# Two-layer convolution, MLP and gated-embedding trunk with a final norm

A Trainium2 kernel in raw Bass, and a series of changes to it. Each change is traced through the code, then its result is given.

The kernel runs two layers on 256 tokens: a gated depthwise convolution in the first and a short convolution in the second, each followed by a squared-ReLU MLP and a gated embedding, with a norm at the end. SP streams weight blocks of 512 columns into `raw`; ACT copies each eighth of a block into the F32R tensor `whi`, DVE writes the remainder to `wlo`, and PE multiplies the split operands into pairs of PSUM banks. While one block is being split, ACT and DVE process the product of the block before it. They add the residual or apply the activation, and transpose the result through the DRAM tensor `staged` into `xt`, the source of the next operand. Everything is ordered by counted semaphores such as `hi_ready`, `lo_ready`, `half_used`, `acc_free`, `res_ready` and `tr_ready`, and several buffers reuse the space of earlier phases.

## The inputs

The reference program's inputs, by name, type and shape:

~~~text
x: float32 [1, 256, 2048]
p: float32 [2, 1, 256, 256]
norm_mix: float32 [2, 2048]
norm_mlp: float32 [2, 2048]
norm_ple: float32 [2, 2048]
cf_w_pw1: float32 [1, 2048, 4096]
cf_b_pw1: float32 [1, 4096]
cf_w_dw: float32 [1, 31, 2048]
cf_b_dw: float32 [1, 2048]
cf_norm: float32 [1, 2048]
cf_w_pw2: float32 [1, 2048, 2048]
cf_b_pw2: float32 [1, 2048]
sc_w_in: float32 [1, 2048, 6144]
sc_w_conv: float32 [1, 3, 2048]
sc_w_out: float32 [1, 2048, 2048]
mlp_w1: float32 [2, 2048, 8192]
mlp_w2: float32 [2, 8192, 2048]
ple_w_proj: float32 [2, 256, 2048]
ple_w_gate: float32 [2, 2048, 2048]
norm_final: float32 [2048]
~~~

## The kernel

This version passes the check below. Parts that the changes do not touch are left out, as marked.

~~~python
from contextlib import ExitStack
import concourse.bass as bass
from concourse import mybir
F32 = mybir.dt.float32
F32R = mybir.dt.float32r
ALU = mybir.AluOpType
ACT = mybir.ActivationFunctionType
AX = mybir.AxisListType
P = 128
EPS = 1e-6
NB = 512
KC = 16
HALVES = 8
TILES = 4
BLOCKS = 4
SLOTS = 4
FIELDS = ("b", "a", "T", "x", "o", "t", "xh", "s", "hd")
class Place:
    def __init__(self, n):
        self.b, self.a, self.T, self.x, self.o, self.t, self.xh, self.s, self.hd = (n[f] for f in FIELDS)
    def counts(self):
        return dict(zip(FIELDS, (self.b, self.a, self.T, self.x, self.o, self.t, self.xh, self.s, self.hd)))
class Unit(Place):
    def __init__(self, kind, at, per):
        super().__init__(at)
        self.kind, self.per = kind, dict(per)
    def shifted(self, by, rounds):
        n = self.counts()
        return Unit(self.kind, {f: n[f] + rounds * by[f] if by[f] else n[f] for f in FIELDS}, self.per)
class Result(Place):
    def __init__(self, unit, j):
        n, per = unit.counts(), unit.per
        super().__init__({f: n[f] + per[f] * j if f in per else n[f] for f in FIELDS})
        self.kind, self.j, self.pair = unit.kind, j, j % 2
        self.transposed = "T" in per
class Steps:
    def __init__(self, engine, sem):
        self.engine, self.sem, self.n, self.emitted = engine, sem, 0, 0
    def mark(self, instruction):
        instruction.then_inc(self.sem, 1)
        self.n = self.n + 1
        self.emitted += 1
        return self.n
    def wait(self, n=None):
        self.engine.wait_ge(self.sem, self.n if n is None else n)
    def loop(self, i, start, per):
        self.kept = (self.n, self.emitted, start, per)
        if per:
            self.n = self.n + (i - start) * per
    def end(self, stop):
        n, emitted, start, per = self.kept
        assert self.emitted - emitted == per, (self.emitted - emitted, per)
        self.n = n + (stop - start) * per
def trunk(nc, t_in, out):
    x, p = t_in["x"], t_in["p"]
    _, SEQ, D = x.shape
    DEPTH, _, _, PLE = p.shape
    WA = t_in["cf_w_dw"].shape[1]
    WB = t_in["sc_w_conv"].shape[1]
    assert SEQ == 2 * P and D == KC * P == BLOCKS * NB and DEPTH == 2 and PLE == 2 * P
    GROUPS = t_in["mlp_w1"].shape[2] // D
    PAD = WA - 1
    UNITS = 8
    UC = 2 * P
    CHUNKS = 2 * UNITS
    RPG = P // KC
    ROW_DW, ROW_BDW, ROW_CFN = 0, 4 * RPG, 4 * RPG + 1
    ROW_MIX, ROW_MLP, ROW_PLE, ROW_SC = 4 * RPG + 2, 4 * RPG + 4, 4 * RPG + 6, 5 * RPG
    ROW_BV = ROW_SC + WB
    ROW_BG = ROW_BV + 1
    NROWS = ROW_BG + 1
    ROW_LOADS = 10
    SHARE = 3 * D // 8
    Q = P // TILES
    staged = nc.dram_tensor("staged", [P, 2 * NB], F32).ap()
    staged_rows = staged.rearrange("(f j) (k n) -> f (j k) n", j=TILES, n=P)
    at = dict(b=1, a=HALVES, T=1, x=0, o=0, t=0, xh=UNITS, s=BLOCKS, hd=0)
    def place(kind, per, blocks=BLOCKS):
        u = Unit(kind, at, dict(per, b=1, a=1))
        for f in FIELDS:
            n = u.per.get(f, 0)
            at[f] += n * BLOCKS if f not in "ba" else blocks
        return u
    RES = dict(T=1, x=1, o=1, t=1, xh=4, s=1)
    pw2 = place("pw2", RES)
    HID = dict(T=1, x=1, o=1, t=1, xh=1, hd=1)
    def place_mlp():
        up, down = [], []
        up.append(place("hidden", HID))
        for g in range(GROUPS):
            down_after = g < GROUPS - 1
            down.append(place("add" if down_after else "mlp_out", {} if down_after else RES))
            if down_after:
                up.append(place("hidden", HID))
        return up, down
    mlp = [place_mlp()]
    gate = [place("gate", RES)]
    win = Unit("win", at, dict(b=3, a=3, T=2, x=1, t=2, xh=1))
    for f, n in dict(b=3, a=3, T=2, x=1, t=2, xh=1).items():
        at[f] += n * BLOCKS
    wout = place("w_out", RES)
    mlp.append(place_mlp())
    gate.append(place("gate_last", dict(t=1, s=1)))
    NORM_CONV, NORM_MLP, NORM_PLE, NORM_WIN, NORM_FINAL = 1, (2, 5), (3, 6), 4, 7
    def distance(u, v):
        return {f: v.counts()[f] - u.counts()[f] for f in FIELDS}
    ctx = ExitStack()
    with ctx:
        def sb(name, shape, dt=F32):
            return ctx.enter_context(nc.sbuf_tensor(name, shape, dt))
        def sem(name):
            return ctx.enter_context(nc.semaphore(name))
        h = sb("h", [P, 2, D])
        raw = sb("raw", [P, TILES, 4, NB])
        front = ExitStack()
        def early(name, shape):
            return front.enter_context(nc.sbuf_tensor(name, shape, F32))
        xT = early("xT", [P, KC, 2 * P])
        conv = early("conv", [P, KC, 2 * P])
        raw2 = early("raw2", [P, TILES, 4, NB])
        wproj = early("wproj", [P, DEPTH, 2, D])
        front.close()
        X = [(sb("a_hi", [P, KC, 2 * P], F32R), sb("a_lo", [P, KC, 2 * P], F32R))]
        whi = sb("whi", [P, SLOTS, 2, NB], F32R)
        wlo = sb("wlo", [P, SLOTS, 2, NB], F32R)
        X.append((sb("b_hi", [P, KC, 2 * P], F32R), sb("b_lo", [P, KC, 2 * P], F32R)))
        late_hi, late_lo = (X[0][i][:, :, :].rearrange("p (e c h) n -> p e c (h n)", c=2, h=2) for i in range(2))
        rings = [raw, raw2]
        emb = sb("emb", [P, DEPTH, 2, D])
        rows = emb[:, 0, 0, 0:6 * P].rearrange("p (g n) -> p g n", n=P)
        gains = emb[:, 0, 0, :]
        vpad = sb("vpad", [P, 4, PAD + 2 * P])
        res = sb("res", [P, 2, NB])
        work = sb("work", [P, 4, NB])
        zb = work[:, 0:2, :]
        val = work[:, 2:4, :]
        bias2 = emb[:, 1, 1, :]
        prows = sb("prows", [P, DEPTH, 2, PLE])
        ones_rb = sb("ones_rb", [P, P + 2 * P])
        pT = sb("pT", [P, 2 * DEPTH, 2 * P])
        turned = prows[:, :, :, :].rearrange("p l m n -> p (l m n)").rearrange("p (k t) -> p k t", t=Q)
        xt = pT[:, :, :].rearrange("p c n -> p (c n)")
        xt_cols = xt.rearrange("p (m c n) -> p c m n", m=2, c=4)
        vec_rows = sb("vec_rows", [P, NROWS * KC])
        vec = vec_rows[:, :].rearrange("p (r c) -> p c r", c=KC)
        sq_sum = sb("sq_sum", [P, 2 * P])
        ident = sb("ident", [P, P])
        ss = sb("ss", [P, 2, BLOCKS])
        rinv = sb("rinv", [P, 2])
        mean = sb("mean", [P, 2])
        fin = sb("fin", [P, 2])
        fin_t = sb("fin_t", [P, 2])
        table_t = sb("table_t", [P, 3])
        odd = sb("odd", [P, 2 * P])
        table = sb("table", [P, 2 + 2 * BLOCKS])
        root = sb("root", [P, 2])
        ones = ones_rb[:, 0:P]
        rb = ones_rb[:, P:3 * P]
        sig = zb.rearrange("p m (c n) -> p (m c) n", n=2 * P)
        sq = val.rearrange("p m (c n) -> p (m c) n", n=2 * P)
        y3 = zb.rearrange("p m (c n) -> p (m c) n", n=2 * P)
        rb_parts = res[:, 0, 0:2 * P], res[:, 1, 0:2 * P]
        acc = ctx.enter_context(nc.psum_tensor("acc", [P, 6, NB], F32))
        tp = ctx.enter_context(nc.psum_tensor("tp", [P, 4, 2 * P], F32))
        def x_banks(j):
            return tp if j == BLOCKS - 1 else acc[:, 2 * j:2 * j + 2, :].rearrange("p a (c n) -> p (a c) n", n=2 * P)
        junk, junk2 = (tp[:, 2 * i:2 * i + 2, :].rearrange("p c n -> p (c n)") for i in range(2))
        ssb = tp[:, 2, :]
        vec_banks = [acc[:, b, :] for b in range(2)]
        diag = work[:, 0, 0:2 * P].rearrange("p (m q) -> p m q", m=2)
        rinv_banks = acc[:, 2, 0:2 * P]
        def emb_pair(e):
            return acc[:, 2 * (e % 3):2 * (e % 3) + 2, :]
# ... lines 174 to 178 left out
        ss_act, ss_dve = sem("ss_act"), sem("ss_dve")
        relu_ready, sq_half, biased = sem("relu_ready"), sem("sq_half"), sem("biased")
        gate_done, val_done, sigm_ready, glu_done = (
            sem("gate_done"), sem("val_done"), sem("sigm_ready"), sem("glu_done"))
# ... lines 183 to 187 left out
        tr_ready, staged_ready, xt_ready = sem("tr_ready"), sem("staged_ready"), sem("xt_ready")
        xhi_ready, y_ready = sem("xhi_ready"), sem("y_ready")
        ss_ready, junk_written = sem("ss_ready"), sem("junk_written")
        vpad_ready, conv_dve = sem("vpad_ready"), sem("conv_dve")
# ... lines 192 to 203 left out
        block = ctx.enter_context(nc.Block())
        def cols(j):
            return bass.ds(j * NB, NB)
        def by_halves(operand):
            return operand.rearrange("p k (m n) -> p k m n", m=2)
        def xtok(j):
            return x[0, :, j * NB:(j + 1) * NB].rearrange("(m q) n -> q m n", q=P)
        @block.sync
        def _(sp):
            def tile(b, q, src):
                sp.wait_ge(lo_ready, HALVES * b - HALVES + 2 * q + 2)
                nc.sync.dma_start(raw[:, q, :, :], src).then_inc(raw_ready[q], 16)
            def load(b, w, col, row=0, back=None):
                for q in range(TILES):
                    tile(b, q, w[bass.ds(row + q * 4 * P, 4 * P), bass.ds(col, NB)]
                         .rearrange("(c r) n -> r c n", r=P))
                    if q == 0 and back is not None:
                        back()
            def stage(T):
                sp.wait_ge(tr_ready, T + 1)
                for i in range(TILES):
                    nc.sync.dma_start(staged_rows[:, :, i * Q:(i + 1) * Q], turned[i * Q:(i + 1) * Q, :, :]
                                      ).then_inc(staged_ready, 16)
                sp.wait_ge(staged_ready, 64 * T + 64)
            def exchange(r):
                if not r.transposed:
                    return None
                def back():
                    stage(r.T)
                    nc.sync.dma_start(xt, staged).then_inc(xt_ready, 16)
                return back
            def load_unit(unit, w, before, col=0, row=0):
                for j in range(2):
                    back = None if before is None else exchange(Result(before, BLOCKS - 2 + j))
                    load(unit.b + j, w, j * NB + col, row, back)
                with sp.Fori(2, BLOCKS) as j:
                    load(unit.b + j, w, j * NB + col, row, exchange(Result(unit, j - 2)))
# ... lines 241 to 249 left out
            def stage_product(j):
                stage(win.T + 2 * j)
                for m in range(2):
                    nc.sync.dma_start(vpad[:, :, PAD + m * P:PAD + m * P + P],
                                      staged[:, m * NB:(m + 1) * NB].rearrange("p (c n) -> p c n", n=P)
                                      ).then_inc(vpad_ready, 16)
            def load_win(next_j, product, gated):
                for part, first, back in ((0, D, product), (1, 2 * D, gated), (2, 0, None)):
                    load(win.b - 3 + 3 * next_j + part, t_in["sc_w_in"][0], next_j * NB + first - NB, back=back)
            def gate_turn(j):
                stage(win.T + 2 * j + 1)
                nc.sync.dma_start(xt, staged).then_inc(xt_ready, 16)
            def load_pair(u):
                ring, w = u % 2, t_in["cf_w_pw1"][0]
                for half, ready, col in ((0, gate_w, D + u * UC), (1, val_w, u * UC)):
                    for q in range(TILES):
                        nc.sync.dma_start(rings[ring][:, q, :, half * UC:(half + 1) * UC],
                                          w[q * 4 * P:(q + 1) * 4 * P, col:col + UC]
                                          .rearrange("(c r) n -> r c n", r=P)).then_inc(ready[ring][q], 16)
            nc.sync.sem_inc(staged_ready, 64)
            for j in range(BLOCKS):
                nc.sync.dma_start(h[:, :, j * NB:(j + 1) * NB], xtok(j)).then_inc(x_ready[j], 16)
            load_pair(0)
            load_pair(1)
# ... lines 274 to 300 left out
        def _(pe):
            def transpose_group(parts, dst=tp):
                for c, m, src in parts:
                    last = nc.tensor.transpose(dst[:, c, m * P:(m + 1) * P], src, ident[:, :])
                last.then_inc(tp_done, 1)
            def half(b, e, pair, xhi, xlo, chunks, first, last):
                pe.wait_ge(lo_ready, HALVES * b + e + 1)
                for m in range(2):
# ... lines 309 to 316 left out
            def multiply(b, a, pair, xin, ready=None, each=2):
                xhi, xlo = xin
                if not (isinstance(a, int) and a < 2):
                    pe.wait_ge(acc_free, a - 1)
                for e in range(HALVES):
                    if ready and e % each == 0:
                        pe.wait_ge(ready[0], ready[1] + e // each + 1)
                    half(b, e, pair, xhi, xlo, (2 * e, 2 * e + 1), e == 0, e == HALVES - 1)
            def multiply_unit(unit, xin, ready, each=2):
                multiply(unit.b, unit.a, 0, xin, ready, each)
                with pe.Fori(1, BLOCKS) as j:
                    multiply(unit.b + j, unit.a + j, j % 2, xin)
# ... lines 329 to 338 left out
            def params():
                pe.wait_ge(rows_ready, 16 * ROW_LOADS)
                pe.wait_ge(x_copied_a, 1)
                for g, used in enumerate((P, P, P, (WA % RPG) * KC, P, (NROWS % RPG) * KC)):
                    last = nc.tensor.transpose(vec_banks[g // 4][:, (g % 4) * P:(g % 4) * P + used],
                                               rows[0:used, g, :], ident[0:used, 0:used])
                last.then_inc(vec_ready, 1)
# ... lines 346 to 422 left out
            for e in range(HALVES):
                pe.wait_ge(lo_ready, HALVES * (g1.b + BLOCKS - 1) + (e + 1 if e < SLOTS - 1 else HALVES))
                mm = last_half(0, e)
            mm.then_inc(m_done, 1)
# ... lines 427 to 430 left out
        def _(act):
            def split_hi(b, e):
                if e % 2 == 0:
                    act.wait_ge(raw_ready[e // 2], 16 * b)
                act.wait_ge(half_used, HALVES * b + e + 1 - SLOTS)
                nc.scalar.activation(whi[:, e % SLOTS, :, :],
                                     raw[:, e // 2, 2 * (e % 2):2 * (e % 2) + 2, :],
                                     ACT.Copy).then_inc(hi_ready, 1)
            def squares(n, src, j):
                for m in range(2):
                    if m:
                        act.wait_ge(junk_written, n + 1)
                    elif not (isinstance(n, int) and n == 0):
                        act.wait_ge(ss_ready, n)
                    ins = nc.scalar.activation(junk, src(m), ACT.Square,
                                               accum_out=ss[:, m, bass.ds(j, 1)])
                    ins.then_inc(ss_ready if m else junk_written, 1)
            def process(r):
                if r.kind == "hidden":
                    act.wait_ge(half_used, HALVES * r.b + HALVES)
                    act.wait_ge(acc_free, r.a)
                    act.wait_ge(res_ready, r.t)
                    act.wait_ge(tr_ready, r.T)
                    for m in range(2):
                        relu = nc.scalar.activation(zb[:, m:m + 1, :], acc[:, bass.ds(2 * r.pair + m, 1), :],
                                                    ACT.Relu, scale=rinv[:, m:m + 1])
                        relu.then_inc(relu_ready, 1)
                        act.wait_ge(relu_ready, 2 * r.hd + m + 1)
                        if m:
                            nc.scalar.sem_inc(acc_free, 1)
                        nc.scalar.activation(res[:, m, :], zb[:, m, :], ACT.Square).then_inc((sq_half, res_ready)[m], 1)
                if r.kind in ("gate", "gate_last"):
                    first = 2 if r.kind == "gate" else 2 + BLOCKS
                    nc.scalar.activation(table[:, bass.ds(r.j + first, 1)], ident[:, 0:1], ACT.Sigmoid)
                    act.wait_ge(half_used, HALVES * r.b + HALVES)
                    act.wait_ge(acc_free, r.a)
                    act.wait_ge(res_ready, r.t)
                    for m in range(2):
                        last = nc.scalar.activation(zb[:, m:m + 1, :], acc[:, bass.ds(2 * r.pair + m, 1), :],
                                                    ACT.Sigmoid, scale=rinv[:, m:m + 1])
                    last.then_inc(acc_free, 1)
                if r.kind in ("pw2", "mlp_out", "w_out"):
                    keep(r)
            def keep(r):
                act.wait_ge(res_ready, r.t + 1)
                if r.kind != "gate_last":
                    nc.scalar.activation(h[:, :, cols(r.j)], res[:, :, :], ACT.Copy)
                squares(r.s, lambda m: res[:, m, :], r.j)
            def operand_hi(x, j, dst, gain=None):
                act.wait_ge(xt_ready, 16 * x + 16)
                if gain is None:
                    nc.scalar.activation(by_halves(dst[0])[:, bass.ds(4 * j, 4), :, :], xt_cols,
                                         ACT.Copy).then_inc(xhi_ready, 1)
                    return
                for c in range(4):
                    nc.scalar.activation(
                        by_halves(dst[0])[:, bass.ds(4 * j + c, 1), :, :], xt_cols[:, c:c + 1, :, :], ACT.Copy,
                        scale=vec[:, bass.ds(4 * j + c, 1), gain]).then_inc(xhi_ready, 1)
            def run(b, before=None, after=None, between=None):
                for e in range(HALVES):
                    if e == 3 and before:
                        before()
                    split_hi(b, e)
                    if between:
                        between(e)
                if after:
                    after()
            def take_root(n, src=None, dst=None):
                act.wait_ge(mean_ready, n + 1)
                nc.scalar.activation(root[:, :] if dst is None else dst, mean[:, :] if src is None else src,
                                     ACT.Sqrt).then_inc(root_ready, 1)
            def run_behind(b, r, dst, gain=None, new_norm=None):
                def after():
                    if r.transposed:
                        operand_hi(r.x, r.j, dst, gain)
                def between(e):
                    if e == 6 and new_norm is not None:
                        take_root(new_norm)
                    if e == 4 and r.kind in ("gate", "gate_last"):
                        keep(r)
                run(b, lambda: process(r), after, between=between)
            def run_unit(u, dst, gain, prev, prev_dst, prev_gain, new_norm=None):
                run_behind(u.b, Result(prev, BLOCKS - 1), prev_dst, prev_gain, new_norm)
                with act.Fori(1, BLOCKS) as j:
                    run_behind(u.b + j, Result(u, j - 1), dst, gain)
            def run_mlp(layer, u, prev):
                up, down = mlp[layer]
                hid, gain = X[1 - u], ROW_PLE + layer
                by = distance(up[0], up[1])
                run_unit(up[0], hid, None, prev, X[u], ROW_MLP + layer, NORM_MLP[layer])
# ... lines 521 to 539 left out
            act.wait_ge(const_ready, 3)
            nc.scalar.activation(table[:, 0:1], ident[:, 0:1], ACT.Sqrt)
            def x_square(j, m, square):
                act.wait_ge(x_ready[j], 16)
                nc.scalar.activation(square, h[:, m, j * NB:(j + 1) * NB], ACT.Square,
                                     accum_out=ss[:, m, j:j + 1]).then_inc(ss_act, 1)
            def x_copy(j):
                act.wait_ge(tp_done, j + 1)
                nc.scalar.activation(xT[:, 4 * j:4 * j + 4, :], x_banks(j)[:, :, :], ACT.Copy).then_inc(x_copied_a, 1)
            x_square(0, 0, pT[:, 0:2, :].rearrange("p c n -> p (c n)"))
            x_square(0, 1, work[:, 0, :])
            x_copy(0)
            x_square(1, 0, res[:, 0, :])
# ... lines 553 to 565 left out
            def gate_sigmoid(n):
                act.wait_ge(gate_done, n + 1)
                if n >= 4:
                    act.wait_ge(glu_done, n - 3)
                nc.scalar.activation(sig[:, n % 4, :], acc[:, n % 3, 0:UC], ACT.Sigmoid,
                                     bias=vec[:, n, ROW_BG:ROW_BG + 1]).then_inc(sigm_ready, 1)
            def conv_square(n):
                act.wait_ge(conv_done, n + 1)
                if n >= 4:
                    act.wait_ge(sq_used, n - 3)
                nc.scalar.activation(sq[:, n % 4, :], conv[:, n, :], ACT.Square).then_inc(sq_ready, 1)
            def embedding_out(e):
                act.wait_ge(emb_done, e + 1)
                nc.scalar.activation(emb[:, e // BLOCKS, :, (e % BLOCKS) * NB:(e % BLOCKS + 1) * NB],
                                     emb_pair(e), ACT.Copy).then_inc(acc_free, 1)
# ... lines 581 to 595 left out
            def silu_sigmoid(i):
                act.wait_ge(n_ready, i + 1)
                if i >= 4:
                    act.wait_ge(y_full, i - 3)
                nc.scalar.activation(work[:, i % 4, :], conv[:, 2 * i:2 * i + 2, :].rearrange("p c n -> p (c n)"),
                                     ACT.Sigmoid).then_inc(silu_ready, 1)
            def silu_hi(i):
                act.wait_ge(y_full, i + 1)
                nc.scalar.activation(X[1][0][:, 2 * i:2 * i + 2, :], conv[:, 2 * i:2 * i + 2, :],
                                     ACT.Copy).then_inc(xhi_ready, 1)
            take_root(NORM_CONV, *rb_parts)
            act.wait_ge(biased, BLOCKS)
            embedding_out(4)
            silu_sigmoid(0)
            for i in range(1, UNITS):
# ... lines 611 to 614 left out
                if 3 <= i < UNITS - 1:
                    split_hi(pw2.b, i + 1)
                if i == 4:
                    embedding_out(7)
            silu_hi(UNITS - 1)
            with act.Fori(1, BLOCKS) as j:
                run_behind(pw2.b + j, Result(pw2, j - 1), X[0], ROW_MLP)
            run_mlp(0, 0, pw2)
            run_unit(gate[0], X[1], ROW_MIX + 1, mlp[0][1][-1], X[0], ROW_PLE, NORM_PLE[0])
            def short_out_hi(j):
                act.wait_ge(y3_ready, j + 1)
                nc.scalar.activation(X[0][0][:, bass.ds(4 * j, 4), :], y3, ACT.Copy).then_inc(xhi_ready, 1)
            run_behind(win.b, Result(gate[0], BLOCKS - 1), X[1], ROW_MIX + 1, NORM_WIN)
            run(win.b + 1)
            run(win.b + 2)
# ... lines 630 to 636 left out
            run_mlp(1, 1, wout)
            g1 = gate[1]
            run_behind(g1.b, Result(mlp[1][1][-1], BLOCKS - 1), X[1], ROW_PLE + 1, NORM_PLE[1])
            with act.Fori(1, BLOCKS - 1) as j:
                run_behind(g1.b + j, Result(g1, j - 1), None)
            def late_split_hi(b, e):
                if e % 2 == 0:
                    act.wait_ge(raw_ready[e // 2], 16 * b)
                act.wait_ge(half_used, HALVES * g1.b)
                nc.scalar.activation(late_hi[:, e - SLOTS, :, :],
                                     raw[:, e // 2, 2 * (e % 2):2 * (e % 2) + 2, :],
                                     ACT.Copy).then_inc(hi_ready, 1)
            r = Result(g1, BLOCKS - 2)
            for e in range(SLOTS - 1):
                split_hi(r.b + 1, e)
            for e in range(SLOTS, HALVES):
                late_split_hi(r.b + 1, e)
            split_hi(r.b + 1, SLOTS - 1)
            process(r)
            keep(r)
            last = Result(g1, BLOCKS - 1)
            act.wait_ge(res_ready, last.t)
            for m in range(2):
                act.wait_ge(m_done, m + 1)
                nc.scalar.activation(zb[:, m, :], acc[:, 2 + m, :], ACT.Sigmoid,
                                     scale=rinv[:, m:m + 1]).then_inc(m_sig, 1)
                nc.scalar.activation(table_t[:, m:m + 1], ident[:, 0:1], ACT.Sqrt)
                act.wait_ge(ss_ready, last.s)
                act.wait_ge(m_res, m + 1)
                nc.scalar.activation((junk, junk2)[m], res[:, m, :], ACT.Square,
# ... lines 667 to 669 left out
                if m == 0:
                    nc.scalar.activation(table_t[:, 2:3], ident[:, 0:1], ACT.Sigmoid)
                act.wait_ge(m_norm, m + 1)
                nc.scalar.activation(h[:, m, 0:SHARE], h[:, m, 0:SHARE], ACT.Copy,
                                     scale=fin[:, m:m + 1]).then_inc(out_act, 1)
        @block.vector
        def _(dve):
            steps = Steps(dve, dve_step)
            def split_lo(b, e):
                dve.wait_ge(hi_ready, HALVES * b + e + 1)
                nc.vector.tensor_tensor(wlo[:, e % SLOTS, :, :],
                                        raw[:, e // 2, 2 * (e % 2):2 * (e % 2) + 2, :],
                                        whi[:, e % SLOTS, :, :].bitcast(F32),
                                        ALU.subtract).then_inc(lo_ready, 1)
            def product(b, a):
                dve.wait_ge(half_used, HALVES * b + HALVES)
                if not (isinstance(a, int) and a == 0):
                    dve.wait_ge(acc_free, a)
            def pair_half(pair, m):
                return acc[:, bass.ds(2 * pair + m, 1), :]
            def scaled(dst, pair, bias_row=None):
                for m in range(2):
                    if bias_row is None:
                        last = nc.vector.tensor_scalar(dst[:, m:m + 1, :], pair_half(pair, m),
                                                       rinv[:, m:m + 1], None, ALU.mult)
                    else:
                        last = nc.vector.scalar_tensor_tensor(
                            dst[:, m:m + 1, :], pair_half(pair, m), rinv[:, m:m + 1],
                            bias[:, bias_row:bias_row + 1, :], ALU.mult, ALU.add)
                last.then_inc(acc_free, 1)
            def process(r):
                if r.kind in ("hidden", "gate", "gate_last"):
                    return
                product(r.b, r.a)
                both = acc[:, bass.ds(2 * r.pair, 2), :]
                here = h[:, :, cols(r.j)]
                if r.kind == "add":
                    dve.wait_ge(ss_ready, r.s)
                    nc.vector.tensor_tensor(here, both, here, ALU.add).then_inc(acc_free, 1)
                    return
                dve.wait_ge(tr_ready, r.T)
                dve.wait_ge(ss_ready, r.s)
                nc.vector.tensor_tensor(res[:, :, :], both, here, ALU.add).then_inc(acc_free, 1)
                dve.wait_ge(acc_free, r.a + 1)
                nc.vector.sem_inc(res_ready, 1)
            def add_gated(r):
                dve.wait_ge(acc_free, r.a + 1)
                steps.mark(nc.vector.tensor_tensor(zb, zb, emb[:, 0 if r.kind == "gate" else 1, :, cols(r.j)],
                                                   ALU.mult))
                steps.wait()
                dve.wait_ge(tr_ready, r.T)
                dve.wait_ge(ss_ready, r.s)
                nc.vector.tensor_tensor(res[:, :, :], zb, h[:, :, cols(r.j)], ALU.add).then_inc(res_ready, 1)
                if r.kind == "gate_last":
                    dve.wait_ge(res_ready, r.t + 1)
                    nc.vector.tensor_tensor(h[:, :, cols(r.j)], res[:, :, :],
                                            gains[:, cols(r.j)].unsqueeze(1).to_broadcast([P, 2, NB]), ALU.mult)
            turned_blocks = turned.rearrange("p (j k) t -> p j k t", j=TILES)
            res_blocks = res[:, :, :].rearrange("p m (c f j) -> p j (m c) f", j=TILES, c=4)
            def turn(T, t):
                dve.wait_ge(res_ready, t + 1)
                dve.wait_ge(staged_ready, 64 * T)
                nc.vector.transpose(out=turned_blocks, in_=res_blocks).then_inc(tr_ready, 1)
            def turn_hidden(r):
                dve.wait_ge(staged_ready, 64 * r.T)
                dve.wait_ge(sq_half, r.hd + 1)
                nc.vector.transpose(out=turned_blocks[:, :, 0:4, :], in_=res_blocks[:, :, 0:4, :])
                dve.wait_ge(res_ready, r.t + 1)
                nc.vector.transpose(out=turned_blocks[:, :, 4:8, :], in_=res_blocks[:, :, 4:8, :]).then_inc(tr_ready, 1)
            def operand_lo(xh, j, dst, gain=None):
                if gain is None:
                    dve.wait_ge(xhi_ready, xh + 1)
                    last = nc.vector.tensor_tensor(by_halves(dst[1])[:, bass.ds(4 * j, 4), :, :], xt_cols,
                                                   by_halves(dst[0])[:, bass.ds(4 * j, 4), :, :].bitcast(F32),
                                                   ALU.subtract)
                else:
                    for c in range(4):
                        dve.wait_ge(xhi_ready, xh + c + 1)
                        last = nc.vector.scalar_tensor_tensor(
                            by_halves(dst[1])[:, bass.ds(4 * j + c, 1), :, :], xt_cols[:, c:c + 1, :, :],
                            vec[:, bass.ds(4 * j + c, 1), gain],
                            by_halves(dst[0])[:, bass.ds(4 * j + c, 1), :, :].bitcast(F32), ALU.mult, ALU.subtract)
                last.then_inc(operand_ready, 1)
            def inverse_root(n, total, m, y, t):
                nc.vector.tensor_scalar(m, total, 1.0 / D, EPS, ALU.mult, ALU.add).then_inc(mean_ready, 1)
                dve.wait_ge(root_ready, n + 1)
                steps.mark(nc.vector.reciprocal(y, t))
                steps.wait()
                steps.mark(nc.vector.tensor_tensor(t, y, y, ALU.mult))
                steps.wait()
                steps.mark(nc.vector.scalar_tensor_tensor(t, t, -0.5, m, ALU.mult, ALU.mult))
                steps.wait()
                steps.mark(nc.vector.scalar_tensor_tensor(y, t, 1.5, y, ALU.add, ALU.mult))
                steps.wait()
            def norm(n, groups):
                dve.wait_ge(ss_ready, groups)
                steps.mark(nc.vector.tensor_reduce(rinv[:, :], ss[:, :, :], AX.X, ALU.add))
                steps.wait()
                inverse_root(n, rinv[:, :], mean[:, :], rinv[:, :], root[:, :])
            def run(b, before=None, after=None, between=None):
                for e in range(HALVES):
                    if e == 3 and before:
                        before()
                    split_lo(b, e)
                    if between:
                        between(e)
                if after:
                    after()
            def run_behind(b, r, dst, gain=None, new_norm=None):
                def after():
                    if r.transposed:
                        operand_lo(r.xh, r.j, dst, gain)
                def before():
                    process(r)
                    if r.kind == "gate":
                        add_gated(r)
                    if r.kind == "hidden":
                        turn_hidden(r)
                    elif r.transposed:
                        turn(r.T, r.t)
                def between(e):
                    if e == 3 and r.kind == "gate_last":
                        add_gated(r)
                    if e == 6 and new_norm is not None:
                        norm(*new_norm)
                run(b, before, after, between)
            def run_unit(u, dst, gain, prev, prev_dst, prev_gain, new_norm=None):
                run_behind(u.b, Result(prev, BLOCKS - 1), prev_dst, prev_gain,
                           None if new_norm is None else (new_norm, u.s))
                with dve.Fori(1, BLOCKS) as j:
                    steps.loop(j, 1, 1 if u.kind in ("gate", "gate_last") else 0)
                    run_behind(u.b + j, Result(u, j - 1), dst, gain)
                steps.end(BLOCKS)
            def run_mlp(layer, u, prev):
                up, down = mlp[layer]
                hid, gain = X[1 - u], ROW_PLE + layer
                by = distance(up[0], up[1])
# ... lines 807 to 812 left out
            def x_square(j):
                dve.wait_ge(x_ready[j], 16)
                nc.vector.scalar_tensor_tensor(work[:, j, :], h[:, 1, j * NB:(j + 1) * NB], 1.0,
                                               h[:, 1, j * NB:(j + 1) * NB], ALU.mult, ALU.mult,
                                               accum_out=ss[:, 1, j:j + 1]).then_inc(ss_dve, 1)
            def x_copy(j):
                dve.wait_ge(tp_done, j + 1)
                nc.vector.tensor_copy(xT[:, 4 * j:4 * j + 4, :], x_banks(j)[:, :, :]).then_inc(x_copied_v, 1)
# ... lines 821 to 826 left out
            dve.wait_ge(ss_act, 5)
            norm(0, BLOCKS)
            dve.wait_ge(const_ready, 3)
            for m in range(2):
                last = nc.vector.tensor_scalar(diag[:, m, :], ident[:, :], rinv[:, m:m + 1], None, ALU.mult)
            last.then_inc(diag_ready, 1)
            x_copy(3)
# ... lines 834 to 842 left out
            def glu(n):
                dve.wait_ge(sigm_ready, n + 1)
                dve.wait_ge(val_done, n + 1)
                nc.vector.scalar_tensor_tensor(vpad[:, n % 4, PAD:], acc[:, 3 + n % 3, 0:UC],
                                               vec[:, n, ROW_BV:ROW_BV + 1], sig[:, n % 4, :],
                                               ALU.add, ALU.mult).then_inc(glu_done, 1)
            def taps(n):
                for k in range(WA):
# ... lines 851 to 862 left out
                steps.wait()
                nc.vector.tensor_tensor(conv[:, n, :], conv[:, n, :], odd[:, :], ALU.add).then_inc(conv_done, 1)
            def add_squares(n):
                dve.wait_ge(sq_ready, n + 1)
# ... lines 867 to 885 left out
            dve.wait_ge(sum_done, 1)
            nc.vector.tensor_scalar(part, ssb, 1.0 / D, EPS, ALU.mult, ALU.add).then_inc(mean_ready, 1)
            split_lo(pw2.b, 1)
            dve.wait_ge(root_ready, NORM_CONV + 1)
# ... lines 890 to 897 left out
            def normalise(i):
                dve.wait_ge(conv_done, 2 * i + 2)
                for n in (2 * i, 2 * i + 1):
                    last = nc.vector.scalar_tensor_tensor(conv[:, n, :], conv[:, n, :],
                                                          vec[:, n, ROW_CFN:ROW_CFN + 1], rb,
                                                          ALU.mult, ALU.mult)
                last.then_inc(n_ready, 1)
            def swish(i):
                dve.wait_ge(silu_ready, i + 1)
                g = conv[:, 2 * i:2 * i + 2, :].rearrange("p c n -> p (c n)")
                nc.vector.tensor_tensor(g, g, work[:, i % 4, :], ALU.mult).then_inc(y_full, 1)
            def swish_lo(i):
                dve.wait_ge(xhi_ready, i + 1)
                dve.wait_ge(y_full, i + 1)
                nc.vector.tensor_tensor(X[1][1][:, 2 * i:2 * i + 2, :], conv[:, 2 * i:2 * i + 2, :],
                                        X[1][0][:, 2 * i:2 * i + 2, :].bitcast(F32),
                                        ALU.subtract).then_inc(y_ready, 1)
# ... lines 915 to 923 left out
            swish_lo(UNITS - 1)
            dve.wait_ge(biased, BLOCKS)
            with dve.Fori(1, BLOCKS) as j:
                run_behind(pw2.b + j, Result(pw2, j - 1), X[0], ROW_MLP)
            run_mlp(0, 0, pw2)
            run_unit(gate[0], X[1], ROW_MIX + 1, mlp[0][1][-1], X[0], ROW_PLE, NORM_PLE[0])
            def gate_c(a):
                product(a[0], a[1])
                scaled(val, 0)
# ... lines 933 to 942 left out
            def gate_b(j):
                product(win.b + 3 * j + 2, win.a + 3 * j + 2)
                dve.wait_ge(tr_ready, win.T + 2 * j + 1)
                scaled(res, 2)
                dve.wait_ge(acc_free, win.a + 3 * j + 3)
                nc.vector.sem_inc(res_ready, 1)
                turn(win.T + 2 * j + 1, win.t + 2 * j + 1)
# ... lines 950 to 966 left out
            def short_out(j):
# ... lines 968 to 972 left out
                nc.vector.sem_inc(y3_ready, 1)
                dve.wait_ge(xhi_ready, win.xh + j + 1)
                nc.vector.tensor_tensor(X[0][1][:, bass.ds(4 * j, 4), :], y3,
                                        X[0][0][:, bass.ds(4 * j, 4), :].bitcast(F32),
# ... lines 977 to 997 left out
            def late_split_lo(b, e):
                dve.wait_ge(hi_ready, HALVES * b + e)
                nc.vector.tensor_tensor(late_lo[:, e - SLOTS, :, :],
                                        raw[:, e // 2, 2 * (e % 2):2 * (e % 2) + 2, :],
                                        late_hi[:, e - SLOTS, :, :].bitcast(F32),
                                        ALU.subtract).then_inc(lo_ready, 1)
# ... lines 1004 to 1013 left out
            for m in range(2):
# ... lines 1015 to 1017 left out
                steps.wait()
                nc.vector.tensor_tensor(res[:, m, :], zb[:, m, :], h[:, m, tail], ALU.add).then_inc(m_res, 1)
                dve.wait_ge(m_res, m + 1)
                steps.mark(nc.vector.tensor_tensor(h[:, m, tail], res[:, m, :], gains[:, tail], ALU.mult))
                dve.wait_ge(m_ss, m + 1)
                steps.mark(nc.vector.tensor_reduce(total, ss[:, m, :], AX.X, ALU.add))
                steps.wait()
                nc.vector.tensor_scalar(total, total, 1.0 / D, EPS, ALU.mult, ALU.add).then_inc(m_mean, 1)
                dve.wait_ge(m_root, m + 1)
                steps.mark(nc.vector.reciprocal(y, root[:, m:m + 1]))
# ... lines 1028 to 1038 left out
        def _(pool):
            nc.gpsimd.memset(ident[:, :], 0.0).then_inc(const_ready, 1)
            nc.gpsimd.memset(vpad[:, :, 0:PAD], 0.0).then_inc(const_ready, 1)
            pool.wait_ge(const_ready, 2)
# ... lines 1043 to 1045 left out
            pool.wait_ge(val_done, UNITS)
            nc.gpsimd.dma_start(bias2, t_in["cf_b_pw2"][0].partition_broadcast(P)).then_inc(bias2_ready, 16)
            pool.wait_ge(bias2_ready, 16)
            for j in range(BLOCKS):
                nc.gpsimd.tensor_tensor(h[:, :, cols(j)], h[:, :, cols(j)],
                                        bias2[:, cols(j)].unsqueeze(1).to_broadcast([P, 2, NB]),
                                        ALU.add).then_inc(biased, 1)
_INS = ["x", "p", "norm_mix", "norm_mlp", "norm_ple", "cf_w_pw1", "cf_b_pw1", "cf_w_dw", "cf_b_dw",
        "cf_norm", "cf_w_pw2", "cf_b_pw2", "sc_w_in", "sc_w_conv", "sc_w_out", "mlp_w1", "mlp_w2",
        "ple_w_proj", "ple_w_gate", "norm_final"]
def kernel(**inputs):
# ... lines 1057 to 1062 left out
    for name in _INS:
        a = _np.ascontiguousarray(inputs[name])
        arrays[f"in_{name}"] = a
        args[name] = nc.dram_tensor(f"in_{name}", a.shape, _mybir.dt.from_np(a.dtype), kind="ExternalInput").ap()
    shape = arrays["in_x"].shape
    out = nc.dram_tensor("out_0", shape, _mybir.dt.float32, kind="ExternalOutput").ap()
# ... lines 1069 to 1072 left out
~~~

## The check

Each version is built for the chip and then run in the instruction-level simulator with its race detector on. The run must end, and the outputs must be finite and agree with the reference within bounds. A version can fail by a data race (a PSUM bank conflict among them), a semaphore race, a deadlock, NaN or inf, wrong values, a read of memory that it has not written, or a refusal by the build. The simulator fills memory that was never written with NaN and refuses most reads of bytes that still belong to an earlier tile.

## Change 1, to the kernel above

~~~diff
--- before.py
+++ after.py
@@ -152,7 +152,7 @@
         fin_t = sb("fin_t", [P, 2])
         table_t = sb("table_t", [P, 3])
         odd = sb("odd", [P, 2 * P])
-        table = sb("table", [P, 2 + 2 * BLOCKS])
+        table = sb("table", [P, 2])
         root = sb("root", [P, 2])
         ones = ones_rb[:, 0:P]
         rb = ones_rb[:, P:3 * P]
@@ -460,8 +460,7 @@
                             nc.scalar.sem_inc(acc_free, 1)
                         nc.scalar.activation(res[:, m, :], zb[:, m, :], ACT.Square).then_inc((sq_half, res_ready)[m], 1)
                 if r.kind in ("gate", "gate_last"):
-                    first = 2 if r.kind == "gate" else 2 + BLOCKS
-                    nc.scalar.activation(table[:, bass.ds(r.j + first, 1)], ident[:, 0:1], ACT.Sigmoid)
+                    nc.scalar.activation(table[:, 0:1], ident[:, 0:1], ACT.Sigmoid)
                     act.wait_ge(half_used, HALVES * r.b + HALVES)
                     act.wait_ge(acc_free, r.a)
                     act.wait_ge(res_ready, r.t)
@@ -503,9 +502,9 @@
                 def after():
                     if r.transposed:
                         operand_hi(r.x, r.j, dst, gain)
+                    if new_norm is not None:
+                        take_root(new_norm)
                 def between(e):
-                    if e == 6 and new_norm is not None:
-                        take_root(new_norm)
                     if e == 4 and r.kind in ("gate", "gate_last"):
                         keep(r)
                 run(b, lambda: process(r), after, between=between)
@@ -651,6 +650,7 @@
                 split_hi(r.b + 1, e)
             for e in range(SLOTS, HALVES):
                 late_split_hi(r.b + 1, e)
+            nc.scalar.activation(table[:, 0:1], ident[:, 0:1], ACT.Sigmoid)
             split_hi(r.b + 1, SLOTS - 1)
             process(r)
             keep(r)
@@ -779,6 +779,8 @@
                 def after():
                     if r.transposed:
                         operand_lo(r.xh, r.j, dst, gain)
+                    if new_norm is not None:
+                        norm(*new_norm)
                 def before():
                     process(r)
                     if r.kind == "gate":
@@ -790,8 +792,6 @@
                 def between(e):
                     if e == 3 and r.kind == "gate_last":
                         add_gated(r)
-                    if e == 6 and new_norm is not None:
-                        norm(*new_norm)
                 run(b, before, after, between)
             def run_unit(u, dst, gain, prev, prev_dst, prev_gain, new_norm=None):
                 run_behind(u.b, Result(prev, BLOCKS - 1), prev_dst, prev_gain,
~~~

The change narrows `table`, sends the gates' dummy sigmoids to its first column, adds one more such sigmoid near the end, and moves `norm` and `take_root` into `after`. Two things are to be checked: whether successive writes of `table[:, 0:1]` are ordered, and whether ACT's scaled reads of `rinv` in `process` are ordered after the writes of `norm`.

In a gate's `process(r)` the dummy write precedes two real sigmoids on ACT's strict FIFO queue; the last increments `acc_free`. DVE's `add_gated` waits for `acc_free` at `r.a + 1` before it posts `res_ready`, for which ACT's `keep(r)` waits before the next block. Those writes are ordered. The added one is not: before the dummy in `process(r)` stands only `split_hi`, whose `half_used` wait at 8·`r.b` + 8 concerns earlier blocks. That fault lies in the last unit.

The MLP's norm comes far earlier. It now follows `split_lo(b, 7)`, which posts `lo_ready` 8b + 8. `take_root` waits only for `mean_ready`, posted by the `tensor_scalar`; four more DVE instructions follow, from `reciprocal` to the last `scalar_tensor_tensor`, and these two write `rinv`. In block b + 1 ACT's `process(r)` waits for `half_used` 8b + 8, which PE reaches from `lo_ready` 8b + 8, and for `acc_free`, `res_ready` and `tr_ready` counts of earlier results. None lies behind those four instructions. The `Relu` with `scale=rinv[:, m:m + 1]` reads `rinv` unordered with DVE's writes: a data race.

Verdict: it fails with a data race.

Result: the version failed with a data race.

~~~text
RaceCondition: Single-core race (core 0)
READ(rinv) without proper synchronization with prior op WRITE(rinv) which is DVE instruction #681, but this READ is only synchronized with DVE instructions through #677.
Prior Instruction I-10174 : DVE TensorScalarPtr wait:S[dve_step]>=510 out=[dt.float32@rinv_set:[[2, 128], [1, 2]]] in=[dt.float32@root_set:[[2, 128], [1, 2]], 1.5, dt.float32@rinv_set:[[2, 128], [1, 2]]] op0=AluOpType.add reverse0=False op1=AluOpType.mult reverse1=False apply_transpose=False is_tensor_scalar_addr=False is_scalar_tensor_tensor=True is_tensor_tensor_scan=False negate_second_output=False  update:S[dve_step]++1
[cut]
~~~

## Change 2, to the kernel above

~~~diff
--- before.py
+++ after.py
@@ -460,8 +460,7 @@
                             nc.scalar.sem_inc(acc_free, 1)
                         nc.scalar.activation(res[:, m, :], zb[:, m, :], ACT.Square).then_inc((sq_half, res_ready)[m], 1)
                 if r.kind in ("gate", "gate_last"):
-                    first = 2 if r.kind == "gate" else 2 + BLOCKS
-                    nc.scalar.activation(table[:, bass.ds(r.j + first, 1)], ident[:, 0:1], ACT.Sigmoid)
+                    nc.scalar.activation(table[:, 0:1], ident[:, 0:1], ACT.Sigmoid)
                     act.wait_ge(half_used, HALVES * r.b + HALVES)
                     act.wait_ge(acc_free, r.a)
                     act.wait_ge(res_ready, r.t)
@@ -651,6 +650,7 @@
                 split_hi(r.b + 1, e)
             for e in range(SLOTS, HALVES):
                 late_split_hi(r.b + 1, e)
+            nc.scalar.activation(table[:, 0:1], ident[:, 0:1], ACT.Sigmoid)
             split_hi(r.b + 1, SLOTS - 1)
             process(r)
             keep(r)
~~~

The change points the gates' dummy sigmoid at `table[:, 0:1]` instead of a column per result, and issues one more before the last block's final `split_hi`. Two things are to be checked: whether the writes of that column from successive `process` calls are ordered, and whether the added write is ordered with the one in the `process(r)` that follows.

In a gate's `process(r)` the dummy write stands in front of two real sigmoids, the last with `.then_inc(acc_free, 1)`. DVE's `add_gated` waits for `acc_free` at `r.a + 1` and later increments `res_ready`. ACT's `keep(r)` at `e == 4` waits for `res_ready` at `r.t + 1`, and the next dummy comes after that `keep`. Successive `process` calls are ordered through DVE.

The added write carries no increment. After it come `split_hi(r.b + 1, SLOTS - 1)` and then the dummy in `process(r)`, on the same column. The `split_hi` has e = 3, so it skips `raw_ready` and waits for `half_used` at 8·`r.b` + 8. PE reaches that from block `r.b`, which ACT split before the added write. Its own `hi_ready` increment is awaited by nothing on ACT before the second dummy. Issue order alone does not separate the two writes of `table[:, 0:1]`: a data race. Both write the same sigmoid and no printed line reads `table`, so only the detector's rule is broken.

Verdict: it fails with a data race.

Result: the version failed with a data race.

~~~text
RaceCondition: Single-core race (core 0)
WRITE(table) without proper synchronization with prior op WRITE(table) which is Activation instruction #1149, but this WRITE is only synchronized with Activation instructions through #1141.
Prior Instruction I-8680 : ACT Activation out=[dt.float32@table_set:[[10, 128], [1, 1]]] in=[dt.float32@ident_set:[[128, 128], [1, 1]], 0, 1, 0] func=ActivationFunctionType.Sigmoid 
Current Instruction I-8683 : ACT Activation out=[dt.float32@table_set:[[10, 128], [1, 1]]] in=[dt.float32@ident_set:[[128, 128], [1, 1]], 0, 1, 0] func=ActivationFunctionType.Sigmoid 
~~~

## Change 3, to the kernel above

~~~diff
--- before.py
+++ after.py
@@ -152,7 +152,7 @@
         fin_t = sb("fin_t", [P, 2])
         table_t = sb("table_t", [P, 3])
         odd = sb("odd", [P, 2 * P])
-        table = sb("table", [P, 2 + 2 * BLOCKS])
+        table = sb("table", [P, 2])
         root = sb("root", [P, 2])
         ones = ones_rb[:, 0:P]
         rb = ones_rb[:, P:3 * P]
@@ -460,8 +460,7 @@
                             nc.scalar.sem_inc(acc_free, 1)
                         nc.scalar.activation(res[:, m, :], zb[:, m, :], ACT.Square).then_inc((sq_half, res_ready)[m], 1)
                 if r.kind in ("gate", "gate_last"):
-                    first = 2 if r.kind == "gate" else 2 + BLOCKS
-                    nc.scalar.activation(table[:, bass.ds(r.j + first, 1)], ident[:, 0:1], ACT.Sigmoid)
+                    nc.scalar.activation(table[:, 0:1], ident[:, 0:1], ACT.Sigmoid)
                     act.wait_ge(half_used, HALVES * r.b + HALVES)
                     act.wait_ge(acc_free, r.a)
                     act.wait_ge(res_ready, r.t)
~~~

The change narrows `table` to two columns and makes every gate result's dummy sigmoid in `process(r)` write `table[:, 0:1]`. Two things are to be checked: whether every remaining access to `table` stays within two columns, and whether each write of that column, the initial `Sqrt` included, is ordered before the next one.

The old width `2 + 2 * BLOCKS` is 10, and `first` placed the gates' columns from 2 and from 6 upward. With `first` gone, the printed accesses are the `Sqrt` and the gates' dummy `Sigmoid`, both on `table[:, 0:1]`; `table_t` is a separate tensor. Column 0 lies within `[P, 2]`.

The initial `Sqrt` stands ahead of ACT's squares, which post `ss_act`. DVE waits for `ss_act` at 5 before `norm(0, BLOCKS)` posts `mean_ready`, and ACT's `take_root(NORM_CONV, *rb_parts)` waits for `mean_ready` at 2, long before the first gate. Each gate dummy is followed by two real sigmoids, the last posting `acc_free`. The Trainium skill's page "PSUM — Partial Sum Buffer" says ScalarE's queue is strict FIFO and an engine's increment fires on completion, so that count stands behind the dummy. DVE's `add_gated` waits for `acc_free` at `r.a + 1` before posting `res_ready`; ACT's `keep(r)` waits for it at `r.t + 1`. Every `keep` precedes the next dummy, including the `process(r)` written out near the end, so each write is ordered before its successor.

Verdict: it passes the check.

Result: the version passed the check.
